# A change to a kernel

A Trainium2 kernel in raw Bass. Each change is traced through the code before it is run; then its result is given, and at the end why.

## The inputs

From the reference program:

~~~python
D_MODEL = 1024
BATCH = 1
SEQ = 512
DEPTH = 2
HEAD_DIM = 64
N_Q_HEADS = 8
N_KV_HEADS = 2
ATTN_WIDTH = N_Q_HEADS * HEAD_DIM
KV_WIDTH = N_KV_HEADS * HEAD_DIM
LRU_HEADS = 4
LRU_WIDTH = LRU_HEADS * HEAD_DIM
CONV_GROUPS = 4
CONV_WIDTH = CONV_GROUPS * HEAD_DIM
MIX_WIDTH = ATTN_WIDTH + LRU_WIDTH + CONV_WIDTH
IN_SPLITS = (ATTN_WIDTH, KV_WIDTH, KV_WIDTH, LRU_WIDTH, LRU_WIDTH, CONV_WIDTH, CONV_WIDTH, CONV_WIDTH)
IN_PROJ_WIDTH = sum(IN_SPLITS)
WINDOW = 128
BLOCK = 128
LRU_CONV_K = 4
SHORT_CONV_K = 3
LRU_C = 8.0
D_FF = ((8 * D_MODEL // 3 + 127) // 128) * 128
N_SUBLAYERS = 3
N_MOD = 3 * N_SUBLAYERS
EPS = 1e-6
NEG_INF = -1e30
GRID_W = 64
CTX_LEN = 256
N_MIXERS = 4
QBLOCK = 128
ROPE_BASE = 10000.0
LN_EPS = 1e-5
RMS_EPS = 1e-6
NEG_INF_2 = -1e30
DEEPNORM_ALPHA = (2.0 * DEPTH) ** 0.25
DEEPNORM_BETA = (8.0 * DEPTH) ** -0.25
MLA_HEADS = 16
MLA_NOPE_DIM = 64
MLA_ROPE_DIM = 32
MLA_V_DIM = 64
MLA_Q_LORA = 384
MLA_KV_LORA = 256
NA_HEADS = 16
NA_ROWS = 8
def setup_inputs(seed=0):
    out = dict(first_inputs(seed))
    for name, value in second_inputs(seed + 1).items():
        if name != "x":
            out[name + "_2"] = value
    return out
def setup_inputs(seed=0):
    import zlib
    import numpy as np
    out = dict(_drawn_inputs(seed))
    spreads = {}
    factors = {'attn_sinks': 2.971,
     'lru_gate_a_b': 8.0,
     'lru_gate_x_b': 8.0,
     'g_final': 2.831,
     'ctx_2': 5.454,
     'ada_b_2': 8.0,
     'ffn_conv_b_2': 37.583,
     'mla_q_norm_2': 8.0,
     'mla_kv_norm_2': 8.0,
     'mla_w_qb_2': 4.497,
     'na_rpb_2': 64.0}
    for name, (base, spread) in spreads.items():
        noise = np.random.default_rng([zlib.crc32(name.encode()), seed]).standard_normal(out[name].shape)
        drawn = base * np.exp(spread * noise) if base else spread * noise
        out[name] = jnp.asarray(drawn.astype(out[name].dtype))
    for name, factor in factors.items():
        out[name] = (out[name] * factor).astype(out[name].dtype)
    return out
~~~

## The kernel

This version passes the check below. Parts that the changes do not touch are left out, as marked.

~~~python
import numpy as np
import concourse.bass as bass
from concourse import mybir
F32 = mybir.dt.float32
F32R = mybir.dt.float32r
ACT = mybir.ActivationFunctionType
ALU = mybir.AluOpType
AX_X = mybir.AxisListType.X
ds = bass.ds
P = 128
D = 1024
S = 512
C = 256
KD = D // P
DEPTH = 2
FF = 2816
FC = FF // P
HALVES = ((0, 12), (12, FC - 12))
GP = 256
# ... lines 20 to 30 left out
PROLOGUE = 8
Q32 = 32
SUM_SLOTS = 6
T = C + S
NH = 16
PER = 4
# ... lines 37 to 39 left out
ROWS = S // GRID
# ... lines 41 to 44 left out
        self.at = {}
# ... lines 46 to 52 left out
        self.eng, self.sem, self.n = eng, sem, 0
    def step(self, ins):
        ins.then_inc(self.sem, 1)
        self.n = self.n + 1
        return self.n
    def wait(self, value):
        self.eng.wait_ge(self.sem, value)
# ... lines 60 to 102 left out
def gu_step(w, half, norm_first, gemv, conv=None, N=S, ctx=False):
    k0, n = HALVES[half]
    wp = weight_panels(w)
    return dict(kind="gu", iters=n // 2, shapes=[(KD, 2 * P)] * 2, n=n, wait_h=norm_first, gemv=gemv, conv=conv, k0=k0, N=N, ctx=ctx,
                dma=lambda i, j: [(None, wp[:, :, ds((j if conv is None else 1 - j) * FF + k0 * P + (i * 2 if j else i) * (P if j else 2 * P), 2 * P)])],
                totals=dict(g_read=n // 2, product=n // 2, hid_hi=n // 2, hid_lo=n // 2,
                            g_affine=n // 2 if conv is not None else 0, g_conv=n // 2 if conv is not None else 0,
                            u_affine=n // 2 if conv is not None else 0))
SUMS = {None: {}, "ln": {}, "square": dict(squared=KD, square_summed=1), "mean": dict(mean_summed=1)}
# ... lines 112 to 115 left out
    return dict(squared=KD - n, pre_summed=1)
def dn_step(w, half, gate, gemv, N=S, ctx=False, sums=None):
    k0, nk = HALVES[half]
    wp = weight_panels(w)
    return dict(kind="dn", iters=KD // 2, shapes=[(nk, P)] * 2, nk=nk, gate=gate, gemv=gemv, N=N, ctx=ctx, sums=sums,
                dma=lambda i, j: [(None, wp[:, k0:k0 + nk, ds(j * P + i * (2 * P), P)])],
                totals=dict(down0=KD // 2, down1=KD // 2, **(squares_before_tail(1) if sums == "square" else SUMS[sums])))
def proj_step(dma, gate, gemvs=(), ctx_gate=None, sums=None, order=tuple(range(KD))):
    return dict(kind="proj", iters=2, shapes=[(KD, 2 * P)] * 2, gate=gate, gemvs=list(gemvs), ctx_gate=ctx_gate, sums=sums, order=order, N=S, ctx=False,
                dma=dma, totals=dict(proj0=2, proj1=2, **(squares_before_tail(2) if sums == "square" else SUMS[sums])))
# ... lines 126 to 129 left out
def plan_block2(a, col, last_dn):
    steps = []
# ... lines 132 to 164 left out
def mla_in_step(a):
# ... lines 166 to 171 left out
    return dict(kind="mla_in", iters=1, shapes=[(KD, hi - lo) for lo, hi in spans] + [(KD, P)],
                dma=dma,
                totals=dict(low_out=4, low_sq=5, low_sum=2, low_dev=2, low_full=5, low_hi=5, low_lo=5,
                            pe_rot=1, pe_key=1, rope_in=48))
def mla_step(a):
# ... lines 177 to 186 left out
    return dict(kind="mla", iters=n, shapes=[(3, PER * DQ), (2, PER * P)], dma=dma,
                totals=dict(fill_made=11 * n, fill_out=11 * n, q_rot=n,
# ... lines 189 to 194 left out
def na_step(a):
    w = weight_panels(a["na_w_qkv_2"][0])
    def dma(i, j):
        kind, n = NA_PANELS[j]
# ... lines 199 to 202 left out
    return dict(kind="na", iters=1, shapes=[(KD, 2 * P)] * len(NA_PANELS), dma=dma,
                totals=dict(fill_made=na_made(32), fill_out=33, bias_in0=PER // 2 * n * 16 * ROWS, bias_in1=PER // 2 * n * 16 * ROWS,
# ... lines 205 to 222 left out
    kind, n = part[0], part[1]
# ... lines 224 to 227 left out
    return sum(1 for m in range(f + 1) if not na_ends(na_parts(m)[-1]))
def norm_step(mode, A, B=None, N=S, ctx=False, dst="h", then=None, fused=False):
    tot = {}
    if mode != "mod_h":
        tot.update(deviation=1)
    if mode == "ln_x":
        tot.update(centred=KD)
# ... lines 235 to 238 left out
    if mode in ("rms_x", "ln_x"):
        tot.update(x_new=KD)
    if mode in ("rms_h", "mod_h") or then:
        tot.update(h_full=KD, h_hi=KD, h_ready=KD)
    return dict(kind="norm", mode=mode, A=A, B=B, N=N, ctx=ctx, dst=dst, then=then, fused=fused, totals=tot)
def rms_step(then, tail, mods, g=None):
# ... lines 245 to 247 left out
        tot.update(half_used=1, half_added=1, squared=2 * n, square_summed=2)
    if g is not None:
        tot.update(x_new=KD)
    return dict(kind="rms", then=then, tail=tail, mods=mods, g=g, totals=tot)
def ln_step(tail, A, B, then):
# ... lines 253 to 255 left out
        tot.update(ctx_used=1)
    return dict(kind="ln", tail=tail, A=A, B=B, then=then, totals=tot)
def end_step(tail, A, B):
    return dict(kind="end", tail=tail, A=A, B=B,
                totals=dict(half_used=1, half_added=1, mean_summed=2, centred=2 * KD, squared=2 * KD, square_summed=2, deviation=2, r_made=2, r_spread=2,
                            x_scaled=2 * KD, x_new=2 * KD, o_tr=4, o_out=4))
# ... lines 262 to 269 stand in the diff
        gn = lambda s: col["g_norm"] + (l * 3 + s) * KD
        w_gu, w_dn = (a["w_ffn1_gu"][l], a["w_ffn2_gu"][l]), (a["w_ffn1_down"][l], a["w_ffn2_down"][l])
        free = [(8, 14, 18, 23), (55, 61, 65, 70)][l]
        before = steps[-1] if l else None
        steps += [rms_step((m(1), m(0)), before, mods_step(l * MOD_PANELS + 8, m(0), m(2), plus=[(m(1), gn(0))])),
# ... lines 275 to 301 left out
def mixer_step(a, l, gemvs):
# ... lines 303 to 314 left out
    return dict(kind="mixer", iters=1, shapes=[(KD, 2 * P)] * 8, dma=dma, l=l, gemvs=list(gemvs), w=a["w_in"][l],
                totals=dict(in_evac=13, mix_fill=5, lconv=2, gates_mm=2, gates_r=2, gates_i=2, lru_t=1, lru_m=1, lru_q=1, lru_a=1, lru_s=1, v_turned=1, v_in=1,
# ... lines 317 to 327 left out
def build(nc, a, out):
    rows = vector_rows(a)
    col, at = {}, 0
    for name, ap in rows:
        col[name] = at
        at += ap.shape[0]
    n_rows = at
    row_tiles = -(-n_rows // P)
    assert row_tiles == 7 and col["ada_b"] == col["b_mod"] + 2 * G_ADA
    PLAN = plan_block1(a, col)
    PLAN = PLAN + plan_block2(a, col, PLAN[-1])
    n_panels, n_gemvs, n_groups, raw_count = 0, 0, 0, [0, 0]
    for st in PLAN:
# ... lines 341 to 357 left out
    streams = [st for st in PLAN if st["shapes"]]
    for st, following in zip(streams, streams[1:] + [None]):
        st["following"] = following
    for before, st in zip(PLAN, PLAN[1:]):
        st["pre"] = before if before["kind"] in ("rms", "ln") else None
    totals = Counts()
    for st in PLAN:
# ... lines 365 to 368 left out
    place = [0]
    def sb(name, shape, dt=F32, at=None):
        size = 4 * int(np.prod(shape[1:]))
        off = place[0] if at is None else at
        if at is None:
            place[0] += -(-size // 32) * 32
        assert base + off + size <= nc.sbuf_usable_end, (name, base + off + size, nc.sbuf_usable_end)
        return nc.alloc_sbuf_tensor_at(name, shape, dt, offset=base + off)
    x = sb("x", [P, KD * S])
    hc_at = place[0]
    hc = sb("hc", [P, KD * C])
    h_at = place[0]
# ... lines 381 to 386 left out
    g_raw = sb("g_raw", [P, 2, KD, GP])
    acc = sb("acc", [P, 2, GP])
    hid = place[0]
    hid_hi = sb("hid_hi", [P, 12 * S], F32R)
    hid_lo = sb("hid_lo", [P, 12 * S], F32R)
    tmp = place[0]
    gate_t = sb("gate_t", [P, 2, S])
    prod_t = sb("prod_t", [P, 2, S])
    squares = sb("squares", [P, 8, S], at=tmp)
    unit_t = sb("unit_t", [P, 2, S])
    full_t = sb("full_t", [P, 2, S])
    rstd = sb("rstd", [P, S])
    modc = sb("modc", [P, MOD_COLS])
    colv = sb("colv", [P, row_tiles * P])
    c_col = sb("c_col", [P, 3 * KD])
    ident = sb("ident", [P, P])
    mean_m = sb("mean_m", [P, P])
    eps = sb("eps", [P, 2])
    spare = place[0]
# ... lines 406 to 411 stand in the diff
    mk = sb("mk", [P, S], at=hid + 8192)
    mv = sb("mv", [P, 4, P], at=hid + 10240)
    lx = sb("lx", [P, 2, S], at=hid + 12288)
    lg = sb("lg", [P, 2, S], at=hid + 16384)
    sbt = sb("sbt", [P, 2, S], at=tmp + 8192)
    sct = sb("sct", [P, 2, S], at=tmp + 4096)
    sxt = sb("sxt", [P, 2, S], at=hid + 28672)
# ... lines 419 to 467 left out
    sums_t = sb("sums_t", [P, 2 * SUM_SLOTS, 2, 2, 4], at=spare + 12288 + 512 + 384 + 4 * Q32)
# ... lines 469 to 478 left out
    bias_w = (sb("bias_w0", [P, 2, ROWS, WIDE], at=tmp), sb("bias_w1", [P, 2, ROWS, WIDE], at=tmp + 12288))
    na_mask = sb("na_mask", [P, 3, KC_], at=tmp + 3072)
    table = sb("table", [8 * 15, 2, 64], at=spare)
    wide = nc.dram_tensor("bias_rows", [QC, NH * 15 * WIDE], F32, kind="Internal").ap()
    ps_all = nc.alloc_psum_tensor("ps_all", [P, 8, S], F32)
    ps_g, ps_u, ps_d = ps_all[:, 0:2, :], ps_all[:, 2:4, :], ps_all[:, 4:6, :]
# ... lines 485 to 495 stand in the diff
    def whole(g, i):
# ... lines 497 to 502 stand in the diff
        return mq[:, k, :] if k < 4 else lt[:, k - 4, :] if k < 6 else sxt[:, k - 6, :]
# ... lines 504 to 547 left out
    def _(sp):
        def load_panel(st, i, j):
            parts = st["dma"](i, j)
            if not (st["p0"] == 0 and isinstance(i, int) and i == 0 and j < 2):
                sp.wait_ge(sem["w_split_lo"], number(st, i, j) - 1)
            for where, ap in parts:
                dst = w_view(raw, j % 2, st["shapes"][j])
                if where and where[0] == "cols":
                    dst = dst[:, :, where[1]:where[1] + where[2]]
                elif where and where[0] == "k":
                    dst = dst[where[3]:where[4], where[1]:where[2], :]
                sp.dma_start(dst, ap).then_inc(sem[f"raw_in{j % 2}"], 16)
        def gemv_ap(g, i=0):
            g, i = whole(g, i)
            g = G_ORDER[g]
            if g < G_ADA:
                l, w = g // MOD_PANELS, a["w_mod"]
                off = (g % MOD_PANELS) * GP
            else:
# ... lines 567 to 578 stand in the diff
            sp.wait_ge(sem["table_zero"], 1)
            for t in range(2):
# ... lines 581 to 585 left out
                    sp.dma_start(wide[q, t * 120 * WIDE:(t + 1) * 120 * WIDE].rearrange("(m n) -> m n", n=WIDE), table[:, t, 15 - q:15 - q + WIDE]).then_inc(sem["wide_in"], 16)
        early = None
# ... lines 588 to 601 stand in the diff
                    load_panel(st, 0, n)
                sp.wait_ge(sem["down1"], b["down1"])
                sp.dma_start(alibi[:, :, :], a["k_alibi"]).then_inc(sem["misc_in"], 16)
                sp.dma_start(sinks, a["attn_sinks"][l:l + 1, :].broadcast_to([P, NQ])).then_inc(sem["misc_in"], 16)
                for m, name in enumerate(("lru_gate_a_w", "lru_gate_x_w")):
                    for h in range(4):
                        q = HD * (h % 2)
                        sp.wait_ge(sem["consts"], 4)
# ... lines 610 to 612 left out
                for j, n in ((2, 0), (3, 1), (4, None), (5, 2), (6, None), (7, 3), (None, 4)):
                    if j is not None:
# ... lines 615 to 621 stand in the diff
                    load_panel(st, 0, j)
                sp.wait_ge(sem["h_ready"], b["h_ready"])
# ... lines 624 to 626 left out
            elif st["kind"] == "na":
# ... lines 628 to 660 left out
                load_panel(early, 0, 1)
            elif st["shapes"] and st["kind"] in ("gu", "dn", "proj", "mla"):
                def one(i, g, loaded=False):
                    for j in range(0 if loaded else len(st["shapes"])):
                        load_panel(st, i, j)
                    gemvs = half_of(st["gemvs"], i) if st["kind"] == "proj" else ()
# ... lines 667 to 679 stand in the diff
                    one(1, None)
                    continue
                if st.get("gemv") is not None and G_ORDER[st["gemv"]] == G_ADA:
                    for i in range(st["iters"]):
                        one(i, st["gemv"])
                    continue
                start = 0
                if st["p0"] == 0:
                    one(0, st.get("gemv"), True)
                    start = 1
                with sp.Fori(start, st["iters"]) as i:
# ... lines 691 to 697 stand in the diff
        b = PLAN[-1]["base"]
        for t in range(4):
# ... lines 700 to 704 left out
    def _(pool):
        pool.memset(mean_m[:, :], 1.0 / D).then_inc(sem["consts"], 1)
        pool.memset(eps[:, 0:1], EPS_RMS).then_inc(sem["consts"], 1)
        pool.memset(eps[:, 1:2], EPS_LN).then_inc(sem["consts"], 1)
        pool.memset(gate_w[:, :, :, :], 0.0).then_inc(sem["consts"], 1)
# ... lines 710 to 728 left out
        def h_low(b, n, k, N, full, to):
            hi, lo = to
# ... lines 731 to 735 left out
        for st in PLAN:
# ... lines 737 to 742 left out
            elif st["kind"] == "mixer":
                for j in range(7):
                    split_lo(ahead(st, 0, j, True))
                for n, k in enumerate(MIX_ORDER):
                    pool.wait_ge(sem["h_hi"], b["h_hi"] + n + 1)
                    hi, lo = mix_rows(k)
# ... lines 749 to 800 left out
    def rms_act(st, b, act, split_hi_part):
        tail = st["tail"]
        def square(h):
# ... lines 804 to 806 left out
            else:
                act.wait_ge(sem[f"{name}1"], b[f"{name}1"])
# ... lines 809 to 815 stand in the diff
            act.wait_ge(sem["h_full"], b["h_full"] + n + 1)
# ... lines 817 to 828 stand in the diff
            if tail and n == 1:
                square(1)
            if tail and n == 2:
                deviation(1)
            if tail and n in (3, 6):
                split_hi_part(follow, n // 6)
    def ln_act(st, b, act, split_hi):
        tail = st["tail"]
        square_of = squares.rearrange("p k n -> p (k n)")
        def square(n):
            h, k = n // KD, n % KD
            act.wait_ge(sem["centred"], b["centred"] + n + 1)
            nc.scalar.activation(square_of[:, half(k, h)], x[:, half(k, h)], ACT.Square).then_inc(sem["squared"], 1)
        def deviation(h):
            act.wait_ge(sem["square_summed"], b["square_summed"] + h + 1)
            nc.scalar.activation(dev_col[:, 2 * h:2 * h + 2], ln_stats[h][:, 0:2], ACT.Sqrt, bias=eps[:, 1:2]).then_inc(sem["deviation"], 1)
        def high(n):
            h, k = n // KD, n % KD
            act.wait_ge(sem["h_full"], b["h_full"] + n + 1)
            nc.scalar.activation(h_hi[:, half(k, h)], scaled[:, n % 2, :], ACT.Identity, bias=lbs_col[:, k:k + 1]).then_inc(sem["h_hi"], 1)
# ... lines 849 to 866 left out
    def end_act(st, b, act):
        square_of = squares.rearrange("p k n -> p (k n)")
        c_b = st["B"]
        def square(n):
            h, k = n // KD, n % KD
            act.wait_ge(sem["centred"], b["centred"] + n + 1)
            nc.scalar.activation(square_of[:, half(k, h)], x[:, half(k, h)], ACT.Square).then_inc(sem["squared"], 1)
        def deviation(h):
            act.wait_ge(sem["square_summed"], b["square_summed"] + h + 1)
            nc.scalar.activation(dev_col[:, 2 * h:2 * h + 2], ln_stats[h][:, 0:2], ACT.Sqrt, bias=eps[:, 1:2]).then_inc(sem["deviation"], 1)
# ... lines 877 to 1004 left out
        def deviation(n):
            act.wait_ge(sem["low_sum"], b["low_sum"] + n + 1)
            pair = ((ps_g[:, 1, :], ps_s[:, 0:C]), (ps_u[:, 1, :], ps_mod[:, 0:C]))[n]
            for o, i_ in zip((low_rstd[n][:, C:T], low_rstd[n][:, 0:C]), pair):
                ins = nc.scalar.activation(o, i_, ACT.Sqrt, scale=float(D) / (LQ, LKV)[n], bias=eps[:, 0:1])
            ins.then_inc(sem["low_dev"], 1)
# ... lines 1011 to 1119 left out
    def na_act(st, b, act, split_hi):
        permuted = dict(j=GRID // QC, q=QC)
        def fill_out(f, bank):
            parts = na_parts(f)
# ... lines 1124 to 1189 left out
    def _(act):
        ch = Chain(act, sem["act_chain"])
# ... lines 1192 to 1204 left out
        def split_hi(target):
            if target is None:
                return
            st, i, j = target
            if in_parts(st):
                split_first(target)
                split_second(target)
                return
            act.wait_ge(sem[f"raw_in{j % 2}"], raw_need(st, i, j))
            if not (st["p0"] == 0 and isinstance(i, int) and i == 0 and j < 2):
                act.wait_ge(sem["panel_used"], number(st, i, j) - 1)
            nc.scalar.activation(w_view(w_hi, j % 2, st["shapes"][j]), w_view(raw, j % 2, st["shapes"][j]),
                                 ACT.Copy).then_inc(sem["w_split_hi"], 1)
# ... lines 1218 to 1226 left out
        def norm_squares(st, k):
# ... lines 1228 to 1230 left out
            nc.scalar.activation(squares[:, k, 0:N], buf[:, k * N:(k + 1) * N], ACT.Square).then_inc(sem["squared"], 1)
        def norm_deviation(st):
            b, N = st["base"], st["N"]
            act.wait_ge(sem["square_summed"], b["square_summed"] + 1)
            nc.scalar.activation(rstd[:, 0:N], ps_s[:, 0:N], ACT.Sqrt, bias=eps[:, 1:2]).then_inc(sem["deviation"], 1)
# ... lines 1236 to 1238 left out
            nc.scalar.activation(dst_of(st)[0][:, k * N:(k + 1) * N], full_t[:, k % 2, 0:N], ACT.Copy).then_inc(sem["h_hi"], 1)
        for st in PLAN:
# ... lines 1241 to 1260 stand in the diff
                    act.wait_ge(sem["hc_tr"], k + 1)
                    nc.scalar.activation(hc[:, k * C:(k + 1) * C], ps_u[:, k % 2, 0:C], ACT.Copy).then_inc(sem["hc_in"], 1)
            elif st["kind"] == "norm":
                buf, N = src(st)
                if st["mode"] != "mod_h":
                    if "squared" in st["totals"]:
                        for n in ("x_in", "down0", "down1", "proj0", "proj1", "x_new"):
# ... lines 1268 to 1271 left out
                        for k in range(KD):
                            if st["mode"] == "ln_x":
                                act.wait_ge(sem["centred"], b["centred"] + k + 1)
                            nc.scalar.activation(squares[:, k, 0:N], buf[:, k * N:(k + 1) * N], ACT.Square).then_inc(sem["squared"], 1)
                        act.wait_ge(sem["square_summed"], b["square_summed"] + 1)
                    else:
                        act.wait_ge(sem["square_summed"], b["square_summed"])
                    e = eps[:, 1:2] if st["mode"] == "ln_x" else eps[:, 0:1]
                    act.wait_ge(sem["consts"], 4)
                    nc.scalar.activation(rstd[:, 0:N], ps_s[:, 0:N], ACT.Sqrt, bias=e).then_inc(sem["deviation"], 1)
# ... lines 1282 to 1291 left out
            elif st["kind"] == "gu":
# ... lines 1293 to 1299 left out
                def one(i, last):
# ... lines 1301 to 1315 left out
                    else:
                        wc, bc = st["conv"]
                        for c in range(2):
                            cc = st["k0"] + i * 2 + c
                            ins = nc.scalar.activation(gate_t[:, c, 0:N], ps_g[:, c, 0:N], ACT.Identity,
                                                       scale=colv[:, ds(wc + 2 * FC + st["k0"] + FC + c + i * 2, 1)], bias=colv[:, ds(bc + FC + st["k0"] + c + i * 2, 1)])
# ... lines 1322 to 1327 left out
                        for c in range(2):
                            ins = nc.scalar.activation(prod_t[:, c, 0:N], ps_u[:, c, 0:N], ACT.Identity,
                                                       scale=colv[:, ds(wc + 2 * FC + st["k0"] + c + i * 2, 1)], bias=colv[:, ds(bc + st["k0"] + c + i * 2, 1)])
# ... lines 1331 to 1365 left out
                                nc.scalar.activation(squares.rearrange("p k n -> p (k n)")[:, w], v[:, w], ACT.Square).then_inc(sem["squared"], 1)
# ... lines 1367 to 1389 left out
        gemvs = st["gemvs"]
# ... lines 1391 to 1669 left out
    def na_pe(st, b, pe, triple, sum_squares):
        p0 = st["p0"]
        def fill(f, bank):
            parts = na_parts(f)
            if parts is None:
                return
            for m, part in enumerate(parts):
# ... lines 1677 to 1680 left out
                for k in range(KD):
                    x_in = [t[:, k * S:(k + 1) * S] for t in (h_hi, h_lo)]
                    c_in = [t[:, k * C:(k + 1) * C] for t in (ch_hi, ch_lo)]
# ... lines 1684 to 1762 left out
                weigh(u - 1)
        weigh(NA_ALL - 1)
# ... lines 1765 to 1779 stand in the diff
                if b["deviation"]:
                    pe.wait_ge(sem["deviation"], b["deviation"])
            for j in range(2):
                if st["sums"] == "mean":
                    pe.wait_ge(sem[f"{name}{j}"], b[f"{name}{j}"] + i + 1)
                for c in range(per):
                    k = j * per + c
                    if st["sums"] == "square":
                        pe.wait_ge(sem["squared"], b["squared"] + i * (2 * per) + k + 1)
# ... lines 1789 to 1791 left out
            if last:
                ins.then_inc(sem["square_summed" if st["sums"] == "square" else "mean_summed"], 1)
# ... lines 1794 to 1801 left out
        def sum_squares(st):
            b, N = st["base"], st["N"]
            for k in range(KD):
                pe.wait_ge(sem["squared"], b["squared"] + k + 1)
                ins = nc.tensor.matmul(ps_s[:, 0:N], mean_m[:, :], squares[:, k, 0:N], start=(k == 0), stop=(k == KD - 1))
            ins.then_inc(sem["square_summed"], 1)
        def sum_half(st, h):
# ... lines 1809 to 1812 left out
            for m, k in enumerate([0] + ks):
                if m:
                    pe.wait_ge(sem["squared"], b["squared"] + h * len(ks) + m)
# ... lines 1816 to 1818 left out
            ins.then_inc(sem["square_summed"], 1)
        def spread_half(st, h):
            pe.wait_ge(sem["r_made"], st["base"]["r_made"] + h + 1)
            for t in (2 * h, 2 * h + 1):
                ins = nc.tensor.matmul(stats[h][:, (t - 2 * h) * P:(t - 2 * h + 1) * P], r_col[:, t:t + 1].broadcast_to([P, P]), ident[:, :], start=True, stop=True)
            ins.then_inc(sem["r_spread"], 1)
# ... lines 1825 to 1832 stand in the diff
            name = tail_name(tail)
            pe.wait_ge(sem[f"{name}1"], b[f"{name}1"] - 1)
# ... lines 1835 to 1857 left out
        def ln_pe(st):
# ... lines 1859 to 1864 left out
            pe.wait_ge(sem["deviation"], b["deviation"])
# ... lines 1866 to 1906 left out
            pe.wait_ge(sem["deviation"], b["deviation"])
# ... lines 1908 to 1940 left out
        def ln_squares(st, h):
            b = st["base"]
            pe.wait_ge(sem["squared"], b["squared"] + (h + 1) * KD)
# ... lines 1944 to 1950 left out
            ins.then_inc(sem["square_summed"], 1)
        def ln_spread(st, h):
            pe.wait_ge(sem["r_made"], st["base"]["r_made"] + h + 1)
# ... lines 1954 to 1956 left out
        def first_panel(st, banks, j=0):
# ... lines 1958 to 1960 left out
            for h in range(2):
                for k in range(KD):
# ... lines 1963 to 1981 left out
                    if pre["tail"] and st["kind"] != "mla_in" and n == 4:
                        spread_half(pre, 1)
# ... lines 1984 to 1988 left out
        pe.wait_ge(sem["consts"], 4)
# ... lines 1990 to 2025 stand in the diff
                for k in range(KD):
                    if k >= 2:
                        pe.wait_ge(sem["hc_in"], k - 1)
                    for t in range(2):
                        ins = nc.tensor.transpose(ps_u[:, k % 2, t * P:(t + 1) * P], c_rows[:, t, k * P:(k + 1) * P], ident[:, :])
# ... lines 2031 to 2173 left out
        dve.wait_ge(sem["gemv_reduced"], st["need"])
        for lo, hi, bias in st["spans"]:
# ... lines 2176 to 2185 left out
    def rms_dve(st, b, dve, ch):
        V = nc.vector
        tail = st["tail"]
        scale, shift = st["then"]
# ... lines 2190 to 2199 left out
        def turn_over(h):
            dve.wait_ge(sem["deviation"], b["deviation"] + h + 1)
            V.reciprocal(r_col[:, 2 * h:2 * h + 2], dev_col[:, 2 * h:2 * h + 2]).then_inc(sem["r_made"], 1)
        def full(n):
# ... lines 2204 to 2211 left out
            V.scalar_tensor_tensor(scaled[:, n % 2, :], x[:, half(k, h)], s_, stats[h][:, 0:HT], ALU.mult, ALU.mult).then_inc(sem["h_full"], 1)
# ... lines 2213 to 2221 left out
        if st["g"] is not None:
            ch.link(V.tensor_tensor(gs_col, modc[:, scale:scale + KD], colv[:, st["g"]:st["g"] + KD], ALU.mult))
# ... lines 2224 to 2232 stand in the diff
            low_part(n - 1)
            if tail and n == 1:
                add_half(1)
            if tail and n == 4:
                turn_over(1)
# ... lines 2238 to 2245 left out
    def ln_dve(st, b, dve, ch):
        V = nc.vector
        tail = st["tail"]
        scale, shift = (modc[:, c0:c0 + KD] for c0 in st["then"])
# ... lines 2250 to 2267 left out
        def turn_over(h):
            dve.wait_ge(sem["deviation"], b["deviation"] + h + 1)
            V.reciprocal(r_col[:, 2 * h:2 * h + 2], dev_col[:, 2 * h:2 * h + 2]).then_inc(sem["r_made"], 1)
# ... lines 2271 to 2310 left out
    def end_dve(st, b, dve, ch):
        V = nc.vector
        tail = st["tail"]
# ... lines 2314 to 2327 left out
        def turn_over(h):
            dve.wait_ge(sem["deviation"], b["deviation"] + h + 1)
            V.reciprocal(r_col[:, 2 * h:2 * h + 2], dev_col[:, 2 * h:2 * h + 2]).then_inc(sem["r_made"], 1)
        def scale(n):
            h, k = n // KD, n % KD
            if k == 0:
                dve.wait_ge(sem["squared"], b["squared"] + (h + 1) * KD)
# ... lines 2335 to 2358 left out
        dve.wait_ge(sem["squared"], b["squared"] + k + 1)
        ins = nc.vector.tensor_tensor(squares[:, 0, :], squares[:, 0, :], squares[:, k, :], ALU.add)
# ... lines 2361 to 2564 left out
    def na_dve(st, b, dve, ch):
        V = nc.vector
        s_ = lambda n, t: stat[:, 8 * (n % 2) + 2 * t:8 * (n % 2) + 2 * t + 2]
        def most(n):
# ... lines 2569 to 2575 left out
            V.tensor_reduce(s_(n, 1), pair, AX_X, ALU.max, negate=True).then_inc(sem["s_max"], 1)
# ... lines 2577 to 2596 left out
    def _(dve):
        ch = Chain(dve, sem["dve_chain"])
# ... lines 2599 to 2606 stand in the diff
            seen = []
            for t in range(16 if two else 8):
                k = t // 2 if two else t
                cc = (KD * (1 + t % 2) if two else 0) + k
                s, o, w = c_col[:, cc:cc + 1], acc[:, t % 2, :], g_raw[:, slot, k, :]
                if t >= 2:
                    ch.wait(seen[t - 2])
                    ins = nc.vector.scalar_tensor_tensor(o, w, s, o, ALU.mult, ALU.add)
                else:
# ... lines 2616 to 2624 stand in the diff
            for k in range(KD):
                v = buf[:, k * N:(k + 1) * N]
                nc.vector.tensor_tensor(v, v, ps_s[:, 0:N], ALU.subtract).then_inc(sem["centred"], 1)
        def turn_deviation(st):
            N = st["N"]
            dve.wait_ge(sem["deviation"], st["base"]["deviation"] + 1)
            ch.link(nc.vector.reciprocal(rstd[:, 0:N], rstd[:, 0:N]))
        def inner_new(st, k):
# ... lines 2633 to 2636 left out
            nc.vector.tensor_scalar(v, unit, at(colv, st["A"]), at(colv, st["B"]), ALU.mult, ALU.add).then_inc(sem["x_new"], 1)
# ... lines 2638 to 2646 left out
        n_gemv = [0, 0]
        for st in PLAN:
            b = st["base"]
# ... lines 2650 to 2664 stand in the diff
                rms_dve(st, b, dve, ch)
            elif kind == "ln":
# ... lines 2667 to 2669 left out
            elif kind == "norm":
# ... lines 2671 to 2673 left out
                A = lambda k: cols_of[:, st["A"] + k:st["A"] + k + 1]
                B = lambda k: cols_of[:, st["B"] + k:st["B"] + k + 1]
# ... lines 2676 to 2680 left out
                if mode != "mod_h":
                    dve.wait_ge(sem["deviation"], b["deviation"] + 1)
                    ch.link(nc.vector.reciprocal(rstd[:, 0:N], rstd[:, 0:N]))
                for k in range(KD):
# ... lines 2685 to 2692 left out
                    if "h_full" in st["totals"]:
                        if b["h_ready"] + k >= 2:
                            dve.wait_ge(sem["h_ready"], b["h_ready"] + k - 1)
                        scale, shift, given = A(k), None if st["B"] is None else B(k), unit
                        if st["then"]:
                            dve.wait_ge(sem["x_new"], b["x_new"] + k + 1)
                            scale, shift = (modc[:, c0 + k:c0 + k + 1] for c0 in st["then"])
                            given = v
                        nc.vector.tensor_scalar(full_t[:, k % 2, 0:N], given, scale, shift, ALU.mult, ALU.add).then_inc(sem["h_full"], 1)
# ... lines 2702 to 2866 left out
~~~

## The check

Each version is built for the chip and then run in the instruction-level simulator with its race detector on. The run must end, and the outputs must be finite and agree with the reference within bounds. A version can fail by a data race, a semaphore race, a deadlock, NaN or inf, wrong values, a read of memory that it has not written, or a refusal by the build. The simulator fills memory that was never written with NaN and refuses most reads of bytes that still belong to an earlier tile.

## Change 1, to the kernel above

~~~diff
--- before.py
+++ after.py
@@ -262,8 +262,7 @@
 def mods_step(need, lo, hi, plus=(), half=()):
     return dict(kind="mods", need=need, spans=[(lo, hi, lo)] if isinstance(lo, int) else lo, plus=plus, half=half, totals={})
 def plan_block1(a, col):
-    steps = [dict(kind="load", totals=dict(row_tile=7, row_col=7, x_tr=KD, x_in=KD, c_act=1, squared=KD, square_summed=2)),
-             dict(kind="prologue", gemvs=range(PROLOGUE), totals={})]
+    steps = [dict(kind="prologue", gemvs=range(PROLOGUE), totals=dict(c_turned=1, row_tile=7, row_col=7, x_tr=KD, x_in=KD, c_act=1, rows_squared=4, vector_done=PROLOGUE // 2 - 1))]
     M = 2 * MOD_PANELS
     for l in range(DEPTH):
         m = lambda k: l * M + k * KD
@@ -406,6 +405,11 @@
     r_sb = sb("r_sb", [P, S], at=spare + 8192)
     row_in = sb("row_in", [P, row_tiles, P], at=hid)
     x_rows = sb("x_rows", [P, 4, D], at=hid + 4096)
+    g_first = [g_raw[:, n, :, :] for n in range(2)]
+    g_first += [sb(f"g_first_{n}", [P, KD, GP], at=hid + 20480 + 8192 * n)[:, :, :] for n in range(3)]
+    g_first += [sb(f"g_first_{n + 5}", [P, KD, GP], at=at)[:, :, :] for n, at in enumerate((tmp, tmp + 8192, hc_at))]
+    row_squares = sb("row_squares", [P, D], at=h_at + 4 * KD * S)
+    c_in = sb("c_in", [3 * KD, P], at=h_at + 4 * KD * S + 4 * D)
     c_rows = sb("c_rows", [P, 2, D], at=g_raw_at + 8192)
     x_out = sb("x_out", [P, 4, D], at=hid)
     mq = sb("mq", [P, 4, S], at=hid)
@@ -485,11 +489,12 @@
     scaled = ps_all[:, 2:4, 0:HT]
     stats = ps_all[:, 7, :], ps_all[:, 5, :]
     dev_col, r_col, gs_col, ga_col = rstd[:, 0:4], rstd[:, 4:8], rstd[:, 8:8 + KD], rstd[:, 8 + KD:8 + 2 * KD]
+    row_sums = rstd[:, 36:40]
     lgs_col, lga_col, lbs_col, lgb_col = (small[:, 128 + n * KD:128 + (n + 1) * KD] for n in range(4))
     ln_stats = ps_all[:, 5, :], ps_all[:, 7, :]
     ps_mod, ps_s = ps_all[:, 6, :], ps_all[:, 7, :]
     names = sorted(set(totals.at) | {"raw_in0", "raw_in1", "w_split_hi", "w_split_lo", "panel_used",
-                                     "gemv_in0", "gemv_in1", "gemv_done", "gemv_reduced", "fold_made", "rows_in", "const_in", "x_rows_in", "c_rows_in",
+                                     "gemv_in0", "gemv_in1", *(f"first_in{n}" for n in range(PROLOGUE)), "c_in", "gemv_done", "gemv_reduced", "fold_made", "rows_in", "const_in", "x_rows_in", "c_rows_in",
                                      "consts", "act_chain", "dve_chain", "pool_chain", "stored", "table_in", "table_zero", "wide_in",
                                      "part_used", "w_part_hi", "w_part_lo"})
     sem = {n: nc.alloc_semaphore(n) for n in names}
@@ -497,6 +502,8 @@
         return (g + i, 0) if isinstance(i, int) else (g, i)
     def group_of(st, g):
         return st["group0"] + (0 if st.get("gemv") is not None else list(st["gemvs"]).index(g))
+    def sum_place(st, g):
+        return g if st["kind"] == "prologue" else SUM_SLOTS * (group_of(st, g) % 2)
     def gemv_slot(st, g):
         return (g - st["gemvs"][0] + (0 if st["order"] is MIX_ORDER else 1)) % 2
     def mixed(k):
@@ -567,12 +574,15 @@
                 l, w = (g - G_ADA) // ADA_PANELS, a["ada_w_2"]
                 off = ((g - G_ADA) % ADA_PANELS) * GP
             return weight_panels(w[l])[:, :, ds(off + i * GP, GP)]
-        for t in range(row_tiles):
-            for name, ap in rows:
-                lo, hi = max(col[name], t * P), min(col[name] + ap.shape[0], (t + 1) * P)
-                if lo < hi:
-                    sp.dma_start(row_in[lo - t * P:hi - t * P, t, :], ap[lo - col[name]:hi - col[name], :]).then_inc(sem["rows_in"], 16)
+        for name, ap in rows[:3]:
+            sp.dma_start(c_in[col[name]:col[name] + KD, :], ap).then_inc(sem["c_in"], 16)
         sp.dma_start(ident[:, :], a["k_ident"]).then_inc(sem["const_in"], 16)
+        def load_rows():
+            for t in range(row_tiles):
+                for name, ap in rows:
+                    lo, hi = max(col[name], t * P), min(col[name] + ap.shape[0], (t + 1) * P)
+                    if lo < hi:
+                        sp.dma_start(row_in[lo - t * P:hi - t * P, t, :], ap[lo - col[name]:hi - col[name], :]).then_inc(sem["rows_in"], 16)
         def load_tokens(name, dst, sem_name):
             sp.dma_start(dst[:, :, :], a[name][0].rearrange("(t p) n -> p t n", p=P)).then_inc(sem[sem_name], 16)
         def load_biases():
@@ -588,14 +598,14 @@
         for st in PLAN:
             b = st["base"]
             if st["kind"] == "prologue":
-                for n, g in enumerate(st["gemvs"]):
-                    if g >= 1:
-                        sp.wait_ge(sem["gemv_done"], max(g - 1, 0) if n else g)
-                    sp.dma_start(g_raw[:, n % 2, :, :], gemv_ap(g)).then_inc(sem[f"gemv_in{n % 2}"], 16)
-                    if g == 0:
-                        load_tokens("x", x_rows, "x_rows_in")
-                    if g in (3, 5):
-                        load_panel(streams[0], 0, g // 4)
+                load_tokens("x", x_rows, "x_rows_in")
+                for g in st["gemvs"]:
+                    sp.dma_start(g_first[g], gemv_ap(g)).then_inc(sem[f"first_in{g}"], 16)
+                    if g == 1:
+                        load_rows()
+                    if g == 3:
+                        load_panel(streams[0], 0, 0)
+                load_panel(streams[0], 0, 1)
             elif st["kind"] == "mixer":
                 l = st["l"]
                 for n in range(2):
@@ -615,7 +625,7 @@
                         load_panel(st, 0, j)
                     if n is not None and n < len(st["gemvs"]):
                         g = st["gemvs"][n]
-                        sp.wait_ge(sem["gemv_done"], g)
+                        sp.wait_ge(sem["gemv_done"], g - PROLOGUE + 1)
                         sp.dma_start(g_raw[:, 0, :, :], gemv_ap(g)).then_inc(sem["gemv_in0"], 16)
             elif st["kind"] == "mla_in":
                 for j in range(4):
@@ -667,13 +677,13 @@
                     for n, gg in enumerate(gemvs):
                         slot = gemv_slot(st, gg)
                         if st["order"] is MIX_ORDER and gg == st["gemvs"][0]:
-                            sp.wait_ge(sem["gemv_done"], gg)
+                            sp.wait_ge(sem["gemv_done"], gg - PROLOGUE + 1)
                         else:
                             sp.wait_ge(sem["h_ready"], b["h_ready"])
-                            sp.wait_ge(sem["gemv_done"], gg - 1)
+                            sp.wait_ge(sem["gemv_done"], gg - PROLOGUE)
                         sp.dma_start(g_raw[:, slot, :, :], gemv_ap(gg)).then_inc(sem[f"gemv_in{slot}"], 16)
                     if g is not None:
-                        sp.wait_ge(sem["gemv_done"], g + i)
+                        sp.wait_ge(sem["gemv_done"], g - PROLOGUE + 1 + i)
                         sp.dma_start(g_raw[:, 0, :, :], gemv_ap(g, i)).then_inc(sem["gemv_in0"], 16)
                 if st["kind"] == "proj":
                     one(0, None, st is early)
@@ -691,7 +701,7 @@
                     one(i, st.get("gemv"))
                 if st["p0"] == 0:
                     load_biases()
-                    sp.wait_ge(sem["gemv_done"], PROLOGUE)
+                    sp.wait_ge(sem["gemv_reduced"], PROLOGUE)
                     load_tokens("ctx_2", c_rows, "c_rows_in")
                 elif st is streams[1]:
                     spread_biases()
@@ -809,7 +819,7 @@
             for k in tail_of(tail):
                 nc.scalar.activation(squares.rearrange("p k n -> p (k n)")[:, half(k, h)], x[:, half(k, h)], ACT.Square).then_inc(sem["squared"], 1)
         def deviation(h):
-            act.wait_ge(sem["square_summed"], b["square_summed"] + (h + 1 if tail else 0))
+            act.wait_ge(sem["square_summed"], b["square_summed"] + h + 1)
             nc.scalar.activation(dev_col[:, 2 * h:2 * h + 2], stats[h][:, 0:2], ACT.Sqrt, bias=eps[:, 0:1]).then_inc(sem["deviation"], 1)
         def high(n):
             h, k = n // KD, n % KD
@@ -817,12 +827,10 @@
             c0 = st["then"][1] + k
             nc.scalar.activation(h_hi[:, half(k, h)], scaled[:, n % 2, :], ACT.Identity, bias=modc[:, c0:c0 + 1]).then_inc(sem["h_hi"], 1)
         act.wait_ge(sem["consts"], 4)
-        nc.scalar.activation(rstd[:, 32:33], eps[:, 0:1], ACT.Sqrt)
         if tail:
+            nc.scalar.activation(rstd[:, 32:33], eps[:, 0:1], ACT.Sqrt)
             square(0)
-        deviation(0)
-        if not tail:
-            deviation(1)
+            deviation(0)
         follow = tail and ahead(tail, tail["iters"] - 1, 1, True)
         for n in range(2 * KD):
             high(n)
@@ -1241,20 +1249,28 @@
             b = st["base"]
             if st.get("inside"):
                 continue
-            if st["kind"] == "load":
+            if st["kind"] == "prologue":
+                act.wait_ge(sem["c_turned"], 1)
+                nc.scalar.activation(c_col[:, :], ps_u[:, 0, 0:3 * KD], ACT.Silu).then_inc(sem["c_act"], 1)
+                def x_copy(k):
+                    act.wait_ge(sem["x_tr"], k + 1)
+                    nc.scalar.activation(x[:, k * S:(k + 1) * S], ps_g[:, k % 2, :], ACT.Copy).then_inc(sem["x_in"], 1)
+                act.wait_ge(sem["x_rows_in"], 16)
+                for k in range(4):
+                    nc.scalar.activation(row_squares[:, :], x_rows[:, k, :], ACT.Square, accum_out=row_sums[:, k:k + 1]).then_inc(sem["rows_squared"], 1)
+                    act.wait_ge(sem["rows_squared"], k + 1)
+                    x_copy(k)
                 for t in range(row_tiles):
                     act.wait_ge(sem["row_tile"], t + 1)
                     n = min(P, n_rows - t * P)
                     nc.scalar.activation(colv[:, t * P:t * P + n], ps_d[:, t % 2, 0:n], ACT.Copy).then_inc(sem["row_col"], 1)
-                act.wait_ge(sem["row_col"], row_tiles)
-                nc.scalar.activation(c_col[:, :], colv[:, 0:3 * KD], ACT.Silu).then_inc(sem["c_act"], 1)
-                for k in range(KD):
-                    act.wait_ge(sem["x_tr"], k + 1)
-                    nc.scalar.activation(x[:, k * S:(k + 1) * S], ps_g[:, k % 2, :], ACT.Copy).then_inc(sem["x_in"], 1)
-                act.wait_ge(sem["x_in"], KD)
-                for k in range(KD):
-                    nc.scalar.activation(squares[:, k, :], x[:, k * S:(k + 1) * S], ACT.Square).then_inc(sem["squared"], 1)
-                split_hi((streams[0], 0, 0))
+                for k in range(4, KD):
+                    x_copy(k)
+                    if k == 6:
+                        split_hi((streams[0], 0, 0))
+                act.wait_ge(sem["consts"], 4)
+                for h in range(2):
+                    nc.scalar.activation(dev_col[:, 2 * h:2 * h + 2], row_sums[:, 2 * h:2 * h + 2], ACT.Sqrt, bias=eps[:, 0:1], scale=1.0 / D).then_inc(sem["deviation"], 1)
                 split_hi((streams[0], 0, 1))
             elif st["kind"] == "context":
                 for k in range(KD):
@@ -1765,15 +1781,62 @@
     @block.tensor
     def _(pe):
         def reduce_gemv(st, g, n=1):
+            pe.wait_ge(sem["gemv_done"], g - PROLOGUE + 1 + n)
+            fold_group(st, g, n)
+        def reduce_first(st, g):
+            if g < PROLOGUE - 2:
+                pe.wait_ge(sem["vector_done"], g // 2 + 1)
+            else:
+                pe.wait_ge(sem["gemv_done"], 1)
+            fold_group(st, g, 1)
+        def fold_group(st, g, n):
             group = group_of(st, g)
-            pe.wait_ge(sem["gemv_done"], g + n)
             first, both = G_ORDER[g], G_ORDER[g] >= G_ADA
-            parts = sums_t[:, SUM_SLOTS * (group % 2):SUM_SLOTS * (group % 2) + n, :, :, :]
+            place = sum_place(st, g)
+            parts = sums_t[:, place:place + n, :, :, :]
             outs = [(2 * first, True, both), (CTX_COL + 2 * (first - G_ADA) if both else 2 * first, both, True)]
             for t, (c0, start, stop) in enumerate(outs):
                 for q in range(4):
                     ins = nc.tensor.matmul(ps_mod[q * Q32:(q + 1) * Q32, c0:c0 + 2 * n], fold[:, :], parts[:, :, t, :, q], start=start, stop=stop)
             ins.then_inc(sem["gemv_reduced"], 1)
+        def prologue_pe(st):
+            n_in = sum(1 for t in range(row_tiles) for name, ap in rows
+                       if max(col[name], t * P) < min(col[name] + ap.shape[0], (t + 1) * P))
+            def whole_gemv(g):
+                pe.wait_ge(sem[f"first_in{g}"], 16)
+                for h in range(2):
+                    for k in range(KD):
+                        ins = nc.tensor.matmul(ps_mod[:, 2 * g + h:2 * g + h + 1], g_first[g][:, k, h * P:(h + 1) * P], c_col[:, k:k + 1], start=(k == 0), stop=(k == KD - 1))
+                ins.then_inc(sem["gemv_reduced"], 1)
+            def turn_x(k):
+                if k >= 2:
+                    pe.wait_ge(sem["x_in"], k - 1)
+                for t in range(4):
+                    ins = nc.tensor.transpose(ps_g[:, k % 2, t * P:(t + 1) * P], x_rows[:, t, k * P:(k + 1) * P], ident[:, :])
+                ins.then_inc(sem["x_tr"], 1)
+            pe.wait_ge(sem["const_in"], 16)
+            pe.wait_ge(sem["c_in"], 48)
+            nc.tensor.transpose(ps_u[:, 0, 0:3 * KD], c_in[:, :], ident[0:3 * KD, 0:3 * KD]).then_inc(sem["c_turned"], 1)
+            pe.wait_ge(sem["x_rows_in"], 16)
+            for k in range(4):
+                turn_x(k)
+            pe.wait_ge(sem["c_act"], 1)
+            pe.wait_ge(sem["fold_made"], 1)
+            for n in range(PROLOGUE // 2):
+                reduce_first(st, 2 * n)
+                if n == PROLOGUE // 2 - 1:
+                    for h in range(2):
+                        spread_half(PLAN[1], h)
+                whole_gemv(2 * n + 1)
+                if n == 0:
+                    pe.wait_ge(sem["rows_in"], 16 * n_in)
+                    for t in range(row_tiles):
+                        rows_here = min(P, n_rows - t * P)
+                        if t >= 2:
+                            pe.wait_ge(sem["row_col"], t - 1)
+                        nc.tensor.transpose(ps_d[:, t % 2, 0:rows_here], row_in[0:rows_here, t, :], ident[0:rows_here, 0:rows_here]).then_inc(sem["row_tile"], 1)
+                for k in ((4,), (5, 6), (7,), ())[n]:
+                    turn_x(k)
         def sums_of(st, b, i, name, last=False):
             N, per = st["N"], KD // 2 // st["iters"]
             if isinstance(i, int) and i == 0:
@@ -1825,8 +1888,6 @@
         def rms_pe(st):
             b, tail = st["base"], st["tail"]
             if tail is None:
-                for h in range(2):
-                    spread_half(st, h)
                 return
             last = tail["p0"] + 2 * tail["iters"] - 1
             pe.wait_ge(sem["w_split_lo"], last + 1)
@@ -1990,36 +2051,8 @@
         for st in PLAN:
             b = st["base"]
             kind = st["kind"]
-            if kind == "load":
-                pe.wait_ge(sem["const_in"], 16)
-                n_in = sum(1 for t in range(row_tiles) for name, ap in rows
-                           if max(col[name], t * P) < min(col[name] + ap.shape[0], (t + 1) * P))
-                pe.wait_ge(sem["rows_in"], 16 * n_in)
-                for t in range(row_tiles):
-                    n = min(P, n_rows - t * P)
-                    if t >= 2:
-                        pe.wait_ge(sem["row_col"], t - 1)
-                    nc.tensor.transpose(ps_d[:, t % 2, 0:n], row_in[0:n, t, :], ident[0:n, 0:n]).then_inc(sem["row_tile"], 1)
-            elif kind == "prologue":
-                for n, g in enumerate(st["gemvs"]):
-                    if n == 0:
-                        pe.wait_ge(sem["fold_made"], 1)
-                    reduce_gemv(st, g)
-                    for k in range(2 * n - 2, 2 * n) if 1 <= n <= 4 else ():
-                        if k == 0:
-                            pe.wait_ge(sem["x_rows_in"], 16)
-                        if k >= 2:
-                            pe.wait_ge(sem["x_in"], k - 1)
-                        for t in range(4):
-                            ins = nc.tensor.transpose(ps_g[:, k % 2, t * P:(t + 1) * P], x_rows[:, t, k * P:(k + 1) * P], ident[:, :])
-                        ins.then_inc(sem["x_tr"], 1)
-                    for k in range(3 * n - 15, min(3 * n - 12, KD)) if n >= 5 else ():
-                        pe.wait_ge(sem["squared"], k + 1)
-                        for t in range(4):
-                            ins = nc.tensor.matmul(stats[t // 2][:, t % 2:t % 2 + 1], squares[:, k, t * P:(t + 1) * P], mean_m[:, 0:1],
-                                                   start=(k == 0 and t % 2 == 0), stop=(k == KD - 1 and t % 2 == 1))
-                            if k == KD - 1 and t % 2:
-                                ins.then_inc(sem["square_summed"], 1)
+            if kind == "prologue":
+                prologue_pe(st)
             elif kind == "context":
                 pe.wait_ge(sem["c_rows_in"], 16)
                 pe.wait_ge(sem["product"], b["product"])
@@ -2224,9 +2257,7 @@
             ch.link(V.tensor_scalar(ga_col, colv[:, st["g"]:st["g"] + KD], ALPHA, None, ALU.mult))
         if tail:
             dve.wait_ge(sem["half_added"], b["half_added"] + 1)
-        turn_over(0)
-        if not tail:
-            turn_over(1)
+            turn_over(0)
         full(0)
         for n in range(1, 2 * KD):
             full(n)
@@ -2599,8 +2630,7 @@
         def gemv(st, g, slot, i, count):
             group = group_of(st, g)
             dve.wait_ge(sem[f"gemv_in{slot}"], count)
-            if g:
-                dve.wait_ge(sem["gemv_done"], g + i)
+            dve.wait_ge(sem["gemv_done"], g - PROLOGUE + 1 + i)
             if group >= 2:
                 dve.wait_ge(sem["gemv_reduced"], group - 1)
             two = G_ORDER[g] >= G_ADA
@@ -2616,9 +2646,32 @@
                     ins = nc.vector.tensor_scalar(o, w, s, None, ALU.mult)
                 seen.append(ch.step(ins))
             ch.wait(seen[-1])
-            place = SUM_SLOTS * (group % 2) + i
-            nc.vector.tensor_reduce(sums_t[:, ds(place, 1), :, :, :].rearrange("p o t c q -> p (o t c q)"), acc[:, :, :].rearrange("p t (b n) -> p (t b) n", n=Q32),
-                                    AX_X, ALU.add, apply_transpose=True).then_inc(sem["gemv_done"], 1)
+            add_up(sum_place(st, g) + i).then_inc(sem["gemv_done"], 1)
+        def add_up(place):
+            return nc.vector.tensor_reduce(sums_t[:, ds(place, 1), :, :, :].rearrange("p o t c q -> p (o t c q)"), acc[:, :, :].rearrange("p t (b n) -> p (t b) n", n=Q32),
+                                           AX_X, ALU.add, apply_transpose=True)
+        def turn_first(h):
+            dve.wait_ge(sem["deviation"], h + 1)
+            nc.vector.reciprocal(r_col[:, 2 * h:2 * h + 2], dev_col[:, 2 * h:2 * h + 2]).then_inc(sem["r_made"], 1)
+        def first_gemv(st, g):
+            if g:
+                dve.wait_ge(sem["vector_done"], g // 2)
+            dve.wait_ge(sem[f"first_in{g}"], 16)
+            seen = []
+            for k in range(KD):
+                s, o, w = c_col[:, k:k + 1], acc[:, k % 2, :], g_first[g][:, k, :]
+                if k >= 2:
+                    ch.wait(seen[k - 2])
+                    ins = nc.vector.scalar_tensor_tensor(o, w, s, o, ALU.mult, ALU.add)
+                else:
+                    ins = nc.vector.tensor_scalar(o, w, s, None, ALU.mult)
+                seen.append(ch.step(ins))
+            ch.wait(seen[-1])
+            ins = add_up(sum_place(st, g))
+            if g < PROLOGUE - 2:
+                ins.then_inc(sem["vector_done"], 1)
+            else:
+                ins.then_inc(sem["gemv_done"], 1)
         def centre(st):
             b, (buf, N) = st["base"], src(st)
             dve.wait_ge(sem["mean_summed"], b["mean_summed"] + (0 if st["fused"] else 1))
@@ -2650,15 +2703,16 @@
             kind = st["kind"]
             if st.get("inside"):
                 continue
-            if kind == "load":
+            if kind == "prologue":
                 dve.wait_ge(sem["const_in"], 16)
                 nc.vector.tensor_reduce(fold[:, :], ident.rearrange("p (q n) -> p n q", n=Q32), AX_X, ALU.add).then_inc(sem["fold_made"], 1)
                 dve.wait_ge(sem["c_act"], 1)
                 dve.wait_ge(sem["consts"], 4)
-            elif kind == "prologue":
-                for n, g in enumerate(st["gemvs"]):
-                    n_gemv[n % 2] += 16
-                    gemv(st, g, n % 2, 0, n_gemv[n % 2])
+                for g in range(0, PROLOGUE, 2):
+                    if g == PROLOGUE - 2:
+                        for h in range(2):
+                            turn_first(h)
+                    first_gemv(st, g)
             elif kind == "mods":
                 mods_dve(st, dve, ch)
             elif kind == "rms":
~~~

### Trace

1. Hunks in order.
- Plan: "load" is merged into "prologue". Its totals lose `squared` and `square_summed` and gain `c_turned`, `rows_squared` and `vector_done=3`.
- Buffers: eight `g_first` panels, `row_squares`, `c_in`, and `row_sums = rstd[:, 36:40]`.
- Semaphores: `first_in0..7`, `c_in` and the new totals names.
- `sum_place`: slot g in the prologue, otherwise `SUM_SLOTS * (group % 2)`.
- SP: `c_in` loads, `load_rows`, prologue loads without waits, `gemv_done` waits shifted by 7, and the ctx load on `gemv_reduced`.
- ACT: Silu from `ps_u` bank 2, row sums by `accum_out`, deviations in the prologue.
- PE: `reduce_first`, `whole_gemv` into `ps_mod` (bank 6), spreads into banks 7 and 5.
- DVE: `first_gemv`, `turn_first`; `turn_over` only with a tail.

2. Buffer places. `row_in` takes hid+0..3584 and `x_rows` takes hid+4096..20480. Panels 2, 3, 4 take hid+20480..45056, inside 2 * 24576 = 49152. Panels 5 and 6 take tmp..tmp+16384, which is exactly `gate_t`, `prod_t`, `unit_t` and `full_t`; the `squares` writes of the old load step into that range are removed. Panel 7 takes 8192 bytes at `hc_at`, the size of `hc`. Panels 0 and 1 are `g_raw`. The list has eight entries, so index g is right. `row_squares` and `c_in` start 16384 bytes after `h_at`, 4608 bytes in all. The declarations after `h_at` are omitted; the size matches `h_lo` behind `h_hi`. No new space is taken from `place`.

3. Who overwrites these bytes next? `hc` is written by ACT after `hc_tr`, a PE increment later in PE's order than `whole_gemv(7)`. Hid and tmp get gu results only after matmuls that need `h_hi`, hence `h_full` from DVE, after all `first_gemv`. `h_lo` is filled after `h_full` too, and that follows `deviation`, so after the four row squares. These orders hold.

4. C path. Three DMAs give `c_in` 48; PE waits for 48 and `const_in` 16, then transposes [24,128] with `ident[0:24, 0:24]` to `ps_u[:, 0, 0:24]`. ACT waits `c_turned` and applies Silu to the 24 columns. The old source was `colv[:, 0:24]`, the transpose of the same first 24 rows. The `KD`-row slices need each of `rows[:3]` to have eight rows; `vector_rows` is omitted, but `c_col` is used as three groups of KD.

5. ACT row sums. For k = 0..3 ACT squares `x_rows[:, k, :]`, 1024 elements, into `row_squares` with one sum column, then waits `rows_squared` k+1. That closes both the rewrite of `row_squares` and the later ACT read of `row_sums`. Columns 36:40 miss `dev_col`, `r_col`, `gs_col`, `ga_col` (up to 24) and scratch 32. Sqrt with `scale=1.0 / D` and `eps` gives column t for tokens t*128+p, as the old `stats` products did. The accumulator output sums the fp32 results along the free dimension, as the Trainium skill's activation-table page states.

6. The removed `act.wait_ge(sem["row_col"], row_tiles)`: does anything now read `colv` early? In the prologue ACT no longer reads it. DVE's first printed reader is `gs_col` or mods work, after `turn_first` has waited `deviation` 2. Those ACT instructions stand behind all seven row copies and eight x copies. The ScalarE queue is strict FIFO, and the passing code already puts one increment on the last of two activations (`low_dev`) with both outputs consumed. So `colv` and `x` are complete when `deviation` reaches 2. The removed `x_in` KD wait guarded an ACT read of x that is also gone.

7. Deadlock walk, PE against ACT. PE `turn_x(0)`, (1); `turn_x(2)` needs `x_in` 1, `turn_x(3)` needs 2. ACT after Silu squares row 0 and copies x 0 on `x_tr` 1, and so on: `x_in` reaches 4. PE then needs `c_act`, `fold_made` and `vector_done` 1. DVE has `c_act` and `consts`, and does g=0 without waiting for `vector_done`. PE does `whole_gemv(1)`, then seven row transposes with `row_col` t-1, matched by ACT's copies. `turn_x(4)` needs `x_in` 3. Next trip: `vector_done` 2, panel 3, `turn_x(5)` with `x_in` 4, `turn_x(6)` with `x_in` 5; ACT copies 4, 5, 6. ACT's split of panel 0 waits only for a DMA issued without a wait. Third trip: `vector_done` 3, panel 5, `turn_x(7)` with `x_in` 6. ACT copies 7 and makes both deviations. DVE makes `r_made` 1 and 2, then g=6 gives `gemv_done` 1. PE folds 6, spreads with `r_made` 1 and 2, and does panel 7. No cycle.

8. Counts. Prologue `gemv_done` is 1, not 8. For g=8: DVE waits 8-8+1 = 1, PE waits 8-8+1+6 = 7, SP waits 1. For a mixer g the free-slot wait is g-7 completions, formerly g; the alternate slot has g-8, formerly g-1. All shift by 7. `gemv_reduced` still gains one per g, in order 0..7, so `need` = 8 is met. `gemv_in0` now starts at 0 on both sides: the DVE prologue no longer adds to `n_gemv`. Consumers in omitted lines cannot be checked.

9. Sum slots. Prologue slots are 0, 2, 4, 6 of 12. Group 8 writes from slot 0 after `gemv_reduced` 7, when folds 0, 2, 4 have read. Group 9 writes from slot 6 after 8, when fold 6 has read. `acc` reuse: g=2, 4, 6 wait `vector_done` 1, 2, 3, and g=8 waits `gemv_done` 1. Within a panel, even and odd k are chained by `seen[k - 2]`.

10. `whole_gemv`: panel[:, k, half].T @ `c_col[:, k]` is [128,1] in column 2g+h, the column pair that a fold fills with four 32-row quadrants. Could `start` in bank 6 destroy another sum? Per the Trainium skill's PSUM page it clears bits and not data over the bank. In each quadrant a group is closed before the next starts, so finished columns keep their data. The column uses g rather than `G_ORDER[g]`; that table is omitted, but the first mods span is columns 0..15 with `need` 8, so the first eight groups fill it; their order inside is not printed.

11. PSUM banks. Bank 5 gets the second spread after `deviation`, so after ACT's copy of row tile 5. Bank 7 is idle. Bank 2 was read by Silu before `c_act`, which DVE waits for before writing `scaled`. DVE reads bank 6 only after `gemv_reduced` 8, and PE's next write there needs `gemv_done` 7, which DVE makes later.

12. Loads over live bytes: SP's g=8 load into slot 0 waits `gemv_done` 1, behind g=0's reads in DVE order. The ctx load lands in slot 1, which PE read in `whole_gemv(1)`; the new `gemv_reduced` 8 covers that read, where `gemv_done` would not have.

13. Rms without tail: `spread_half(PLAN[1], h)` uses the base of the first rms step, 0, waiting 1 and 2. The three removed calls (deviation, turn-over, spread) each have one replacement, so none is doubled. Any Pool branch or count keyed to the old "load" kind would be omitted code.

14. Weighing: no fault follows from the printed lines. The riskiest new access is the PE read of `g_raw` slot 1, closed by `sp.wait_ge(sem["gemv_reduced"], PROLOGUE)`; next is the `colv` read, closed by the `deviation` waits. The remaining doubt is in `G_ORDER`, `vector_rows` and omitted counts. The forecast is a pass.

Verdict before the run: it passes the check (chance of passing: 82 in 100).

### Result

The version passed the check. It also gave the right result on a Trainium2 chip.

## Why change 1 passed

A near version failed with a data race:

~~~text
RaceCondition: Single-core race (core 0)
WRITE(g_first_5_80) without proper synchronization with prior op READ(ident_69) which is PE instruction #17, but this WRITE is only synchronized with PE instructions through #0. The current op is SDMA packets on HWDGE queue of SP (qSPDynamicHW) engines 0,1,2,3,4,5,6,7,8,9,10,11,12,13,14,15 (#38 on engine 0).
Prior Instruction I-7598 :  PE Matmult out=[dt.float32@ps_all_set+896:[[4096, 128], [1, 128]]] in=[dt.float32@ident_69_set:[[128, 128], [1, 128]], dt.float32@x_rows_74_set+3456:[[4096, 128], [1, 128]]] start_tensor_calc=True stop_tensor_calc=True is_transpose=True tile_size=(128, 128) tile_position=(0, 0)  update:S[x_tr]++1
[cut]
~~~

From that version to this one:

~~~diff
--- before.py
+++ after.py
@@ -408,5 +408,5 @@
     g_first = [g_raw[:, n, :, :] for n in range(2)]
     g_first += [sb(f"g_first_{n}", [P, KD, GP], at=hid + 20480 + 8192 * n)[:, :, :] for n in range(3)]
-    g_first += [sb(f"g_first_{n + 3}", [P, KD, GP], at=tmp + 8192 * n)[:, :, :] for n in range(3)]
+    g_first += [sb(f"g_first_{n + 5}", [P, KD, GP], at=at)[:, :, :] for n, at in enumerate((tmp, tmp + 8192, hc_at))]
     row_squares = sb("row_squares", [P, D], at=h_at + 4 * KD * S)
     c_in = sb("c_in", [3 * KD, P], at=h_at + 4 * KD * S + 4 * D)
~~~

The easiest place to break is where the eight panels land, because SP now issues `sp.dma_start(g_first[g], gemv_ap(g))` with no wait. Each panel is 8 * 256 * 4 = 8192 bytes per partition. From `tmp`, the scratch tensors `gate_t`, `prod_t`, `unit_t` and `full_t` take 4 * 4096 = 16384 bytes, room for exactly two panels. After them come `rstd`, `modc`, `colv`, `c_col` and `ident`; the printed prologue uses all of them but `modc`.

The passing line places only two panels there and the third at `hc_at`, where `hc` has 8 * 256 * 4 = 8192 bytes and is first written in the later context step.

The near version put three panels at `tmp + 8192 * n`. Its `g_first_5` was the third, at tmp+16384, running over the tensors declared after `full_t`. The message names that pair: the SP DMA writes `g_first_5_80` while PE instruction #17 reads `ident_69`. That is the last transpose of `turn_x(3)`: one `c_in` transpose plus sixteen, with input offset 3456 = 3 * 1024 + 3 * 128. The write is ordered with PE only through #0.

The width of `modc` is not printed, so the overlap with `ident` rests on the message. The deciding rule, from code and message, is that a DMA write issued without a wait needs bytes that no instruction unordered with it uses, finished or not.

The trace in hindsight. The forecast was right. Step 2 decided it: panels 5 and 6 fill tmp..tmp+16384 and panel 7 fits `hc` in 8192 bytes; step 3 adds that `hc` is written later. One clause is false: step 12 says `gemv_done` would not have covered the PE read in `whole_gemv(1)`. DVE makes `gemv_done` 1 only after `deviation` 2, which ACT makes after `x_copy(7)`, and that waits for `turn_x(7)`, which PE issues after `whole_gemv(1)`, so that count covers the read as well. The forecast did not rest on it. Step 14 named slot 1 of `g_raw` as the riskiest access, while the near run broke on panel placement, which step 2 had already closed. Steps 2 (what follows `h_at`), 4 (`vector_rows`), 8 (omitted consumers) and 10 (`G_ORDER`) leaned on left-out lines. The pass, with the right result on the chip, settles those doubts for this version.

To carry over. When a change lays prefetch buffers over scratch by raw offset and drops the waits on their DMAs, add up each buffer's bytes against the named tensors it covers, and check that no constant or other tensor in use begins inside the last one.
